# A change to a kernel

A Trainium2 kernel in Tile. Each change is traced through the code before it is run; then its result is given, and at the end why.

## The reference

~~~python
import numpy as np
def setup_inputs():
    batch, seq_len, in_dim, out_dim = 16, 2048, 256, 256
    rank = 16
    return {
        "x": np.random.randn(batch, seq_len, in_dim).astype(np.float32),
        "W": np.random.randn(in_dim, out_dim).astype(np.float32) * 0.02,
        "lora_A": np.random.randn(in_dim, rank).astype(np.float32) * 0.02,
        "lora_B": np.random.randn(rank, out_dim).astype(np.float32) * 0.02,
        "lora_E": np.random.randn(rank).astype(np.float32),
        "scale": np.float32(1.0),
    }
def reference(x: np.ndarray, W: np.ndarray, lora_A: np.ndarray, lora_B: np.ndarray,
              lora_E: np.ndarray, scale: float) -> np.ndarray:
    batch, seq_len, in_dim = x.shape
    out_dim = W.shape[1]
    x_flat = x.reshape(-1, in_dim)
    y = x_flat @ W
    lora_out = x_flat @ lora_A
    lora_out = lora_out * lora_E
    lora_out = lora_out @ lora_B
    y = y + scale * lora_out
    return y.reshape(batch, seq_len, out_dim).astype(np.float32)
import numpy as _np_drawn
_drawn = setup_inputs
def setup_inputs():
    _np_drawn.random.seed(8457646)
    return _drawn()
~~~

## The kernel

This version passes the check below.

~~~python
from contextlib import ExitStack
import concourse.bass as bass
import concourse.tile as tile
from concourse import mybir
from concourse._compat import with_exitstack
P = 128
FP32 = mybir.dt.float32
BF16 = mybir.dt.bfloat16
ALU = mybir.AluOpType
ROWS = 64
N_CHUNKS = 4
N_HOMES = 3
ORDER = [
    ("A",),
    ("L", 0, 0, 8),
    ("L", 0, 8, 24),
    ("L", 0, 24, 40),
    ("L", 0, 40, 64),
    ("L", 1, 0, 32),
    ("L", 1, 32, 64),
    ("L", 2, 0, 16),
    ("L", 2, 16, 64),
    ("S", 0, 0, 40),
    ("S", 0, 40, 64),
    ("L", 3, 0, 32),
    ("L", 3, 32, 64),
    ("S", 1, 0, 64),
    ("S", 2, 0, 64),
    ("S", 3, 0, 64),
]
HELD = (2, 16)
HOLDERS = (("S", 0, 0, 40),)
WARM_UP = 2
CG = 4
GPC = ROWS // CG
N_GROUPS = N_CHUNKS * GPC
NS, NX, NT, NY = 2, 2, 2, 2
UNROLL = 4
@with_exitstack
def kernel_body(
    ctx: ExitStack,
    tc: tile.TileContext,
    x: bass.AP,
    W: bass.AP,
    lora_A: bass.AP,
    lora_B: bass.AP,
    lora_E: bass.AP,
    scale: bass.AP,
    out: bass.AP,
):
    nc = tc.nc
    x_flat = x.flatten_outer_dims()
    out_flat = out.flatten_outer_dims()
    N, K = x_flat.shape
    M = out_flat.shape[1]
    R = lora_B.shape[0]
    KT = K // P
    assert N == N_CHUNKS * ROWS * P and K == M and KT == 2
    x_chunks = x_flat.rearrange("(c p b) k -> c p b k", p=P, b=ROWS)
    y_chunks = out_flat.rearrange("(c p b) m -> c p b m", p=P, b=ROWS)
    sbuf, psum, sem = nc.alloc_sbuf_tensor, nc.alloc_psum_tensor, tc.alloc_semaphore
    homes = [sbuf(f"home{h}", [P, ROWS, K], FP32) for h in range(N_HOMES)]
    stage = [sbuf(f"stage{i}", [P, CG, K], BF16) for i in range(NS)]
    xt = [sbuf(f"xt{i}", [P, CG, P * KT], BF16) for i in range(NX)]
    ident = sbuf("ident", [P, P], FP32)
    w_sb = sbuf("w_sb", [P, KT, M], FP32)
    a_sb = sbuf("a_sb", [P, KT, R], FP32)
    b_sb = sbuf("b_sb", [R, M], FP32)
    e_sb = sbuf("e_sb", [R, 1], FP32)
    ate = sbuf("ate", [R, KT, P], FP32)
    weff = sbuf("weff", [P, KT, M], BF16)
    psum_xt = [psum(f"psum_xt{i}", [P, CG, P], FP32) for i in range(NT)]
    psum_y = [psum(f"psum_y{i}", [P, CG, M], FP32) for i in range(NY)]
    loaded = {op: sem(f"loaded_{op[1]}_{op[2]}") for op in ORDER if op[0] == "L"}
    set_up_loaded = {n: sem(f"loaded_{n}") for n in ("w", "a", "b", "e")}
    waited = {
        op
        for op in ORDER
        if op[0] == "S" and (op in HOLDERS or op[1] < N_CHUNKS - N_HOMES)
    }
    stored = {op: sem(f"stored_{op[1]}_{op[2]}") for op in ORDER if op in waited}
    stored_rest = nc.alloc_semaphore("stored_rest")
    n_rest = sum(op[0] == "S" and op not in waited for op in ORDER)
    ends = sorted((c * ROWS + e) // CG - 1 for kind, c, s, e in (op for op in ORDER if op[0] == "S"))
    s_ident = sem("ident_made")
    s_pe_set_up = sem("pe_set_up")
    s_ate = sem("ate_made")
    s_stage = [sem(f"staged{i}") for i in range(UNROLL)]
    s_turned = sem("turned")
    s_xt = [sem(f"xt_made{i}") for i in range(UNROLL)]
    s_y = sem("multiplied")
    s_free = [sem(f"y_free{i}") for i in range(UNROLL)]
    s_done = sem("rows_done")
    def home(c):
        return homes[c % N_HOMES]
    sync, gpsimd, scalar, vector, tensor = nc.sync, nc.gpsimd, nc.scalar, nc.vector, nc.tensor
    opening = []
    def ahead_of_entry_barrier(nc):
        blocks = nc.main_func.blocks
        for name in opening:
            block = next(b for b in blocks if any(i.name == name for i in b.instructions))
            ins = next(i for i in block.instructions if i.name == name)
            assert not ins.sync_info.on_wait
            block.instructions = [i for i in block.instructions if i.name != name]
            first = blocks[0].instructions
            at = next(
                n for n, i in enumerate(first) if i.engine == ins.engine and isinstance(i, mybir.InstDrain)
            )
            blocks[0].instructions = first[:at] + [ins] + first[at:]
    nc.at_finalize(ahead_of_entry_barrier)
    def sync_program():
        for n, op in enumerate(ORDER):
            if op[0] == "A":
                a = lora_A.rearrange("(q t) r -> q t r", t=KT)
                ins = sync.dma_start(out=a_sb[:], in_=a).then_inc(set_up_loaded["a"], 16)
                opening.append(ins.ins.name)
                continue
            kind, c, s, e = op
            at_home = home(c)[:, s:e, :]
            if kind == "L":
                for st in stored:
                    if st[1] == c - N_HOMES and st[2] < e and s < st[3]:
                        sync.wait_ge(stored[st], 16)
                ins = sync.dma_start(out=at_home, in_=x_chunks[c, :, s:e, :]).then_inc(loaded[op], 16)
                if n == 1:
                    opening.append(ins.ins.name)
            else:
                sync.wait_ge(s_done, ends.index((c * ROWS + e) // CG - 1) + 1)
                sync.dma_start(out=y_chunks[c, :, s:e, :], in_=at_home).then_inc(stored.get(op, stored_rest), 16)
    def gpsimd_program():
        gpsimd.memset(ident[:], 0.0).then_inc(s_ident, 1)
        gpsimd.wait_ge(s_ident, 1)
        gpsimd.affine_select(
            out=ident[:],
            in_=ident[:],
            compare_op=ALU.not_equal,
            fill=1.0,
            base=0,
            pattern=[[-1, P]],
            channel_multiplier=1,
        ).then_inc(s_ident, 1)
        for g in range(N_GROUPS):
            c, b = g // GPC, g % GPC * CG
            for op, landed in loaded.items():
                if op[1:3] == (c, b):
                    gpsimd.wait_ge(landed, 16)
            if (c, b) == HELD:
                for op in HOLDERS:
                    gpsimd.wait_ge(stored[op], 16)
            if g >= NS:
                gpsimd.wait_ge(s_turned, g - NS + 1)
            gpsimd.tensor_copy(out=stage[g % NS][:], in_=home(c)[:, b:b + CG, :]).then_inc(s_stage[g % UNROLL], 1)
        gpsimd.wait_ge(s_turned, N_GROUPS - NS + 1)
        gpsimd.drain().then_inc(s_stage[N_GROUPS % UNROLL], 1)
    def scalar_program():
        for name, to, of in (
            ("w", w_sb, W.rearrange("(q t) m -> q t m", t=KT)),
            ("b", b_sb, lora_B),
            ("e", e_sb, lora_E[:, None]),
        ):
            ins = scalar.dma_start(out=to[:], in_=of).then_inc(set_up_loaded[name], 16)
            opening.append(ins.ins.name)
        for g in range(N_GROUPS):
            c, b = g // GPC, g % GPC * CG
            scalar.wait_ge(s_y, g + 1)
            scalar.copy(out=home(c)[:, b:b + CG, :], in_=psum_y[g % NY][:]).then_inc(s_free[(g + NY) % UNROLL], 1)
            if g in ends:
                scalar.drain().then_inc(s_done, 1)
    def vector_program():
        vector.wait_ge(set_up_loaded["e"], 16)
        vector.wait_ge(s_pe_set_up, 1)
        vector.tensor_scalar(
            out=ate[:],
            in0=psum_y[0][:R, :KT, :P],
            scalar1=e_sb[:],
            scalar2=float(scale),
            op0=ALU.mult,
            op1=ALU.mult,
        ).then_inc(s_ate, 1)
        for g in range(N_GROUPS):
            vector.wait_ge(s_turned, g + 1)
            vector.tensor_copy(out=xt[g % NX][:], in_=psum_xt[g % NT][:].bitcast(BF16)).then_inc(s_xt[g % UNROLL], 1)
            if g == 0:
                vector.wait_ge(set_up_loaded["w"], 16)
                vector.wait_ge(s_pe_set_up, 2)
                vector.tensor_add(out=weff[:], in0=w_sb[:], in1=psum_y[1][:, :KT, :]).then_inc(s_free[0], 1)
                vector.drain().then_inc(s_free[1], 1)
    def tensor_program():
        def turn(i, result=None):
            words = stage[i % NS][:].bitcast(FP32)
            staged = s_stage[i % UNROLL]
            for b in range(CG):
                if b == 0:
                    tensor.wait_ge(staged, 1)
                if b == CG - 1 and result is not None:
                    tensor.wait_ge(s_free[result % UNROLL], 1)
                ins = tensor.transpose(psum_xt[i % NT][:, b, :], words[:, b, :], ident[:])
                if b == 0:
                    ins.then_inc(staged, -1)
            ins.then_inc(s_turned, 1)
        def multiply(i):
            turned, free = s_xt[i % UNROLL], s_free[i % UNROLL]
            for b in range(CG):
                for t in range(KT):
                    if b == t == 0:
                        tensor.wait_ge(turned, 1)
                    ins = tensor.matmul(
                        psum_y[i % NY][:, b, :],
                        xt[i % NX][:, b, t::KT],
                        weff[:, t, :],
                        start=(t == 0),
                        stop=(t == KT - 1),
                    )
                    if b == 0:
                        ins.then_inc((turned, free)[t], -1)
            ins.then_inc(s_y, 1)
        tensor.wait_ge(s_ident, 2)
        for i in range(WARM_UP):
            tensor.matmul(psum_y[1][:, :2, :], ident[:], ident[:, None, :].to_broadcast([P, 4, P]), start=True, stop=True)
        tensor.wait_ge(set_up_loaded["a"], 16)
        for t in range(KT):
            ins = tensor.transpose(psum_y[0][:R, t, :P], a_sb[:, t, :], ident[:])
        ins.then_inc(s_pe_set_up, 1)
        turn(0)
        tensor.wait_ge(set_up_loaded["b"], 16)
        tensor.wait_ge(s_ate, 1)
        for t in range(KT):
            ins = tensor.matmul(psum_y[1][:, t, :], ate[:, t, :], b_sb[:], start=True, stop=True)
        ins.then_inc(s_pe_set_up, 1)
        assert N_GROUPS % UNROLL == 0 and all(UNROLL % n == 0 for n in (NS, NX, NT, NY))
        with tensor.Fori(0, N_GROUPS // UNROLL):
            for i in range(UNROLL):
                turn(i + 1, i)
                multiply(i)
    def wait_for_stores(nc):
        nc.sync.wait_ge(stored_rest, 16 * n_rest).then_inc(stored_rest, -16 * n_rest)
    nc.at_finalize(wait_for_stores)
    with tc.tile_critical(no_gpsimd_drain=True):
        sync_program()
        gpsimd_program()
        scalar_program()
        vector_program()
        tensor_program()
_INS = ['x', 'W', 'lora_A', 'lora_B', 'lora_E', 'scale']
_OUTS = [((16, 2048, 256), 'float32')]
_NUMBERS = {'scale': 1.0}
def kernel(**inputs):
    import numpy as _np
    import concourse.bacc as _bacc
    import concourse.tile as _tile
    from concourse import mybir as _mybir
    from concourse.bass_utils import run_bass_kernel_spmd as _run
    nc = _bacc.Bacc("TRN2", target_bir_lowering=False, num_devices=1)
    arrays, args = {}, []
    for name in _INS:
        if name in _NUMBERS:
            args.append(_NUMBERS[name])
            continue
        a = _np.ascontiguousarray(inputs[name])
        if a.dtype.kind in "iu":
            a = a.astype(_np.int64)
        arrays[f"in_{name}_dram"] = a
        args.append(nc.dram_tensor(f"in_{name}_dram", a.shape, _mybir.dt.from_np(a.dtype), kind="ExternalInput").ap())
    for i, (shape, dtype) in enumerate(_OUTS):
        dt = _mybir.dt.from_np(_np.dtype(dtype))
        args.append(nc.dram_tensor(f"out_{i}_dram", shape, dt, kind="ExternalOutput").ap())
    with _tile.TileContext(nc) as tc:
        kernel_body(tc, *args)
    r = _run(nc, [arrays], core_ids=[0])
    got = tuple(r.results[0][f"out_{i}_dram"] for i in range(len(_OUTS)))
    return got[0]
~~~

## The check

Each version is built for the chip and then run in the instruction-level simulator with its race detector on. The run must end, and the outputs must be finite and agree with the reference within bounds. A version can fail by a data race, a semaphore race, a deadlock, NaN or inf, wrong values, a read of memory that it has not written, or a refusal by the build. The simulator fills memory that was never written with NaN and refuses most reads of bytes that still belong to an earlier tile. Tile gives a tile its slot at its first write; tiles of one tag take their slots in the order in which the code first writes them, while other ready work may be reordered; a deadlock over slots is found when the kernel is built.

## Change 1, to the kernel above

~~~diff
--- before.py
+++ after.py
@@ -24,10 +24,12 @@
     ("S", 0, 40, 64),
     ("L", 3, 0, 32),
     ("L", 3, 32, 64),
-    ("S", 1, 0, 64),
+    ("S", 1, 1, 63),
     ("S", 2, 0, 64),
     ("S", 3, 0, 64),
 ]
+SHARED = 1
+MOST = 120
 HELD = (2, 16)
 HOLDERS = (("S", 0, 0, 40),)
 WARM_UP = 2
@@ -79,6 +81,8 @@
         if op[0] == "S" and (op in HOLDERS or op[1] < N_CHUNKS - N_HOMES)
     }
     stored = {op: sem(f"stored_{op[1]}_{op[2]}") for op in ORDER if op in waited}
+    s_shared = sem("shared_done")
+    shared_stored = sem("shared_stored")
     stored_rest = nc.alloc_semaphore("stored_rest")
     n_rest = sum(op[0] == "S" and op not in waited for op in ORDER)
     ends = sorted((c * ROWS + e) // CG - 1 for kind, c, s, e in (op for op in ORDER if op[0] == "S"))
@@ -125,8 +129,16 @@
                 if n == 1:
                     opening.append(ins.ins.name)
             else:
+                if c == SHARED:
+                    sync.wait_ge(shared_stored, 4 * 16)
                 sync.wait_ge(s_done, ends.index((c * ROWS + e) // CG - 1) + 1)
                 sync.dma_start(out=y_chunks[c, :, s:e, :], in_=at_home).then_inc(stored.get(op, stored_rest), 16)
+    def first_and_last(p):
+        return lambda rows: rows[p, ::ROWS - 1, :]
+    def middles(n, b):
+        return lambda rows: rows[:n, b:b + 3:2, :16]
+    def share(part):
+        gpsimd.dma_start(out=part(y_chunks[SHARED]), in_=part(home(SHARED)[:])).then_inc(shared_stored, 16)
     def gpsimd_program():
         gpsimd.memset(ident[:], 0.0).then_inc(s_ident, 1)
         gpsimd.wait_ge(s_ident, 1)
@@ -145,6 +157,9 @@
                 if op[1:3] == (c, b):
                     gpsimd.wait_ge(landed, 16)
             if (c, b) == HELD:
+                gpsimd.wait_ge(s_shared, 1)
+                for part in (first_and_last(slice(MOST, P)), middles(13, 1), first_and_last(slice(MOST)), middles(12, 5)):
+                    share(part)
                 for op in HOLDERS:
                     gpsimd.wait_ge(stored[op], 16)
             if g >= NS:
@@ -164,6 +179,8 @@
             c, b = g // GPC, g % GPC * CG
             scalar.wait_ge(s_y, g + 1)
             scalar.copy(out=home(c)[:, b:b + CG, :], in_=psum_y[g % NY][:]).then_inc(s_free[(g + NY) % UNROLL], 1)
+            if (c, b + CG) == (SHARED, ROWS):
+                scalar.drain().then_inc(s_shared, 1)
             if g in ends:
                 scalar.drain().then_inc(s_done, 1)
     def vector_program():
~~~

### Trace

1. Hunks in order.
 - `ORDER`: the chunk 1 store becomes `("S", 1, 1, 63)`. It touches `ends`, `s_done` counts and home 1. `SHARED = 1` and `MOST = 120` are new.
 - New semaphores `s_shared` and `shared_stored`.
 - `sync_program`: before the chunk 1 store there is a wait for `shared_stored` at 64. New helpers `first_and_last`, `middles` and `share` issue DMAs from gpsimd.
 - `gpsimd_program`: at `HELD` there is a wait for `s_shared`, then four DMAs from home 1 to `y_chunks[1]`.
 - `scalar_program`: a drain with an increment of `s_shared` when `(c, b + CG) == (1, 64)`.

2. Host-side numbers. `ends` uses `(c * ROWS + e) // CG - 1`. The stores give 40//4-1 = 9, 64//4-1 = 15, 127//4-1 = 30, 192//4-1 = 47 and 256//4-1 = 63. The list is [9, 15, 30, 47, 63], all distinct, where the third was 31 before. Scalar raises `s_done` at g = 9, 15, 30, 47, 63, and sync waits for 1, 2, 3, 4, 5. Chunk 1's store is not in `waited`, because 1 < N_CHUNKS - N_HOMES = 1 is false. It goes to `stored_rest`, and `n_rest` stays 3 with a final wait of 48.

3. Does the chunk 1 store read rows that are not yet computed? It reads b = 1..62. Group 30 covers b = 56..59 and group 31 covers b = 60..63. `s_done` at 3 says only that group 30 is drained, so rows 60, 61 and 62 are not covered by that wait. On its own this would be a race with `scalar.copy` of g = 31.

4. The other wait in front of it is `sync.wait_ge(shared_stored, 4 * 16)`. The only increments of `shared_stored` are the four gpsimd DMAs, 16 each, 64 in total, so the value 64 needs all of them complete. Each is issued after `gpsimd.wait_ge(s_shared, 1)`. The only increment of `s_shared` is on `scalar.drain()` right after the copy of g = 31 (c = 1, b = 60, b + CG = 64). The Trainium skill's page "PSUM — Partial Sum Buffer" states that a drain waits for the engine to go idle, so the increment covers the copies of g = 16..31. The chain is copy 31, drain, `s_shared`, gpsimd DMA, `shared_stored`, sync store. Rows 60..62 are ordered through it, and the short `s_done` count does no damage.

5. Coverage of the output of chunk 1. `rows[p, ::ROWS - 1, :]` has step 63 on length 64, thus b = 0 and 63. The partitions are 120..127 and 0..119, together all 128. Sync writes b = 1..62 on all partitions. Every row of the chunk is written, from the matching place of home 1, since the same lambda slices both sides.

6. Overlap in DRAM. `middles(13, 1)` writes partitions 0..12, b = 1 and 3, columns 0..15. `middles(12, 5)` writes partitions 0..11, b = 5 and 7, columns 0..15. Sync's store later writes those bytes again. Are the two writes ordered? The Trainium skill, in "DMA: Bandwidth & Descriptors", says that neither queue nor engine orders two DMAs, only the full completion count does. Sync waits for 64, the full count of all four, before it issues. The write pair is ordered, and both carry the same values.

7. Are the four gpsimd DMAs disjoint, given that nothing orders them with each other? The two `first_and_last` parts share rows 0 and 63 but no partition. The two `middles` use rows {1, 3} and {5, 7}. No destination byte is shared, and the sources are only read.

8. One semaphore for four DMAs in flight: could a wait pass on a mixture? The hazard is a wait for an intermediate count. Here the single wait asks for the maximum, 64, and nothing else touches the semaphore. No partial set reaches it. `s_shared` has one increment and one wait at 1. Neither wait can be met by different increments.

9. DMA legality. Source and destination are both FP32, so there is no cast. Partitions come from dim 0: [8, 2, 256], [13, 2, 16], [120, 2, 256], [12, 2, 16]. Later dims stay within the row of home 1 (b at most 63). The last dim is contiguous, with runs of 1024 or 64 bytes. A partition start of 120 is a DMA access, not a compute operand. Descriptor counts are at most 240 runs a side, small beside any stated limit. With 13 partitions, SWDGE still posts all 16 increments. Stepped slices such as `t::KT` already occur; `1:4:2` gives indices 1 and 3, and 5:8:2 gives 5 and 7.

10. SBUF space: no tensor is added. The homes take 3*65536 = 196608 bytes, `stage` and `xt` 8192, the rest 512+2048+128+1024+4+1024+1024 = 5764. The sum is 210564 before padding, under the about 208 KiB usable. The descriptor rings of the newly used SWDGE live in the 16 KiB scratch already subtracted from that limit.

11. Could the new waits close a cycle? gpsimd stops at g = 36 (c = 2, b = 16) after staging 0..35. It needs scalar's copy of g = 31, thus `s_y` at 32, thus `multiply(31)`, preceded by `turn(32, 31)`. Stage 32 has been issued and does not depend on stage 36. The tensor loop at that point needs `s_free` from scalar's copy 29, which is upstream too. Nothing there waits for gpsimd beyond group 32.

12. Sync side. Before S1, sync issues S0's two stores and L3's two loads. S0 needs `s_done` 1 and 2 (groups 9 and 15). L3 needs `stored` of S0. None needs group 36. Then sync blocks for 64, which gpsimd issues without waiting for S1; it waits for `HOLDERS` only afterwards, a store issued earlier. The loads for g = 36, `("L", 2, 16, 64)`, were issued before the stores. All of it moves forward. S2 and S3 sit behind S1 in the queue, and no compute waits for them.

13. Is home 1 overwritten while the new DMAs read it? `home(c)` is c % 3, and chunk 4 does not exist, so home 1 gets no later load. Scalar writes home 2 from g = 32 on and home 0 from g = 48. The late reads of home 1 are safe.

14. End of kernel. With `no_gpsimd_drain=True`, could the gpsimd DMAs be unfinished? Sync's wait for 64 precedes S1, which `stored_rest` at 48 includes. They have landed before the end.

15. Neighbours of the new scalar drain: copy 31 before it and the wait for `s_y` 33 after. It changes no count of `s_free`. The gpsimd DMAs follow the stage copy of g = 35 and share no written bytes with it.

16. Weighing. The riskiest access is sync's read of rows 60..62 of home 1 behind an `s_done` count that covers only group 30. `sync.wait_ge(shared_stored, 4 * 16)` together with `gpsimd.wait_ge(s_shared, 1)` closes it, and the same wait orders the doubly written DRAM bytes. A small doubt remains about how the builder treats the stepped slices. The forecast is that this version passes.

Verdict before the run: it passes the check (chance of passing: 88 in 100).

### Result

The version passed the check. It also gave the right result on a Trainium2 chip.

## Why change 1 passed

A near version failed with a data race:

~~~text
RaceCondition: Single-core race (core 0)
WRITE(out_0_dram) without proper synchronization with prior op WRITE(out_0_dram) that updates shared_stored to 32, but this WRITE only waited on shared_stored >= 0. Both are SDMA packets (numbered per (queue, engine) ring, over the whole run, in the order their producers registered them): prior is packets on SWDGE queue 0 (qPoolDynamic) engines 0,1,2,3,4,8,9,10,11,12,13,14,15 (#1 on engine 0); current is packets on SWDGE queue 0 (qPoolDynamic) engines 4,5,6,7,8,9,10,11,12,13,14,15 (#3 on engine 0): the two DMAs spray these bytes over their engines differently (or the simulator does not know wh [cut]
[cut]
~~~

From that version to this one:

~~~diff
--- before.py
+++ after.py
@@ -85,5 +85,5 @@
     shared_stored = sem("shared_stored")
     stored_rest = nc.alloc_semaphore("stored_rest")
-    n_rest =  sum(op[0] == "S" and op not in waited for op in ORDER)
+    n_rest = sum(op[0] == "S" and op not in waited for op in ORDER)
     ends = sorted((c * ROWS + e) // CG - 1 for kind, c, s, e in (op for op in ORDER if op[0] == "S"))
     s_ident = sem("ident_made")
@@ -136,6 +136,6 @@
     def first_and_last(p):
         return lambda rows: rows[p, ::ROWS - 1, :]
-    def middles(n):
-        return lambda rows: rows[:n, 1:4:2, :16]
+    def middles(n, b):
+        return lambda rows: rows[:n, b:b + 3:2, :16]
     def share(part):
         gpsimd.dma_start(out=part(y_chunks[SHARED]), in_=part(home(SHARED)[:])).then_inc(shared_stored, 16)
@@ -159,5 +159,5 @@
             if (c, b) == HELD:
                 gpsimd.wait_ge(s_shared, 1)
-                for part in (first_and_last(slice(MOST, P)), middles(13), first_and_last(slice(MOST)), middles(12)):
+                for part in (first_and_last(slice(MOST, P)), middles(13, 1), first_and_last(slice(MOST)), middles(12, 5)):
                     share(part)
                 for op in HOLDERS:
~~~

The easiest place to break is the set of four Pool DMAs, issued back to back with no wait between them. The skill's DMA page supplies the rule: two DMAs are ordered only by the full completion count, not by queue or engine. `middles(13, 1)` writes partitions 0..12, rows 1 and 3. `middles(12, 5)` writes partitions 0..11, rows 5 and 7. The row argument `b:b + 3:2` keeps their bytes apart, and the two `first_and_last` parts split at `MOST` = 120.

The near version called `middles(13)` and `middles(12)` with fixed `1:4:2`, so both wrote rows 1 and 3 of partitions 0..11. Its message fits: the prior write "updates shared_stored to 32", which is the second DMA. The current one "only waited on shared_stored >= 0", which is likely the fourth. The message lists 13 engines for the prior write and 12 for the current one, matching 13 and 12 partitions, and engines 0 to 3 are only in the prior's list, so equal bytes travel on different engines. Equal values did not excuse the pair.

Sync's store rewrites those columns and also reads rows 60..62, which its `s_done` count does not cover. `sync.wait_ge(shared_stored, 4 * 16)` orders both, because 64 needs all four DMAs and each follows `gpsimd.wait_ge(s_shared, 1)`.

The trace in hindsight. Step 7 decided it: the two `middles` use rows {1, 3} and {5, 7}, so no destination byte is shared among the unordered DMAs. Steps 3, 4 and 6 closed the other real risks, the reads of rows 60..62 and the bytes written twice. Step 16 named the sync read as riskiest, while the near version broke among the Pool DMAs, which step 7 had already tested. The pass settles the doubt about the builder's handling of the stepped slices, and the chip result agrees.

To carry over. When several DMAs are issued in a row on the Pool queue without waits, list each destination's partitions, rows and columns and check every pair for shared bytes, even if the values are equal. Then check that a later overlapping DMA waits for the full sum of their increments.
